# A change to a kernel

A Trainium2 kernel in raw Bass. Each change is traced through the code before it is run; then its result is given, and at the end why.

## The inputs

From the reference program:

~~~python
D_MODEL = 2048
BATCH = 1
SEQ = 256
DEPTH = 1
HEAD_DIM = 128
D_MIX = D_MODEL
GLA_HEADS = D_MIX // 2 // HEAD_DIM
GLA_DK = HEAD_DIM // 2
GLA_DV = HEAD_DIM
GLA_RANK = 16
GLA_TAU = 16.0
GLA_CHUNK = 64
FOX_HEADS = D_MIX // 4 // HEAD_DIM
FOX_BLOCK = 128
MEM_HEADS = 4
MEM_TOKENS = 256
N_OUT_HEADS = GLA_HEADS + FOX_HEADS + MEM_HEADS
D_FF = 4 * D_MODEL
EPS = 1e-6
N_MIXERS = 2
N_A_LAYERS = (DEPTH + N_MIXERS - 1) // N_MIXERS
N_B_LAYERS = DEPTH // N_MIXERS
HGRN_EXPAND = 128
HGRN_HEADS = D_MODEL // HGRN_EXPAND
HGRN_KEY_DIM = HGRN_HEADS * HGRN_EXPAND
HGRN_HEAD_V = D_MODEL // HGRN_HEADS
CHUNK = 64
CONV_WIDTH = 3
FFN_DIM = 5632
_drawn_inputs = setup_inputs
def setup_inputs(seed=0):
    out = dict(first_inputs(seed))
    for name, value in second_inputs(seed + 1).items():
        if name != "x":
            out[name + "_2"] = value
    return out
def setup_inputs(seed=0):
    import zlib
    import numpy as np
    out = dict(_drawn_inputs(seed))
    spreads = {}
    factors = {'fox_q_norm_g': 8.0,
     'fox_k_norm_g': 8.0,
     'mem_norm_g': 6.067,
     'mem_q_norm_g': 8.0,
     'mem_k_norm_g': 8.0,
     'out_norm_g': 4.189,
     'hgrn_gnorm_2': 141.343,
     'norm_pre_mix_2': 15.488,
     'norm_post_mix_2': 29.932,
     'norm_pre_ffn_2': 4.294,
     'norm_post_ffn_2': 77.729,
     'mlp_norm_g': 3.337}
    for name, (base, spread) in spreads.items():
        noise = np.random.default_rng([zlib.crc32(name.encode()), seed]).standard_normal(out[name].shape)
        drawn = base * np.exp(spread * noise) if base else spread * noise
        out[name] = __import__('jax').numpy.asarray(drawn.astype(out[name].dtype))
    for name, factor in factors.items():
        out[name] = (out[name] * factor).astype(out[name].dtype)
    return out
~~~

## The kernel

This version passes the check below. Parts that the changes do not touch are left out, as marked.

~~~python
from contextlib import ExitStack
import itertools
import numpy as np
import concourse.bass as bass
from concourse import mybir
F32 = mybir.dt.float32
F32R = mybir.dt.float32r
BF16 = mybir.dt.bfloat16
U8 = mybir.dt.uint8
ALU = mybir.AluOpType
ACT = mybir.ActivationFunctionType
AX = mybir.AxisListType
P = 128
T = 256
TT = T // P
D = 2048
KC = D // P
COLS = 512
RAW_SLOTS = 6
AHEAD = 5
WARM = 12
BY_TURNS = [(2 * pair + side, t) for pair in range(4) for t in range(2) for side in range(2)]
DFF = 4 * D
FF_BLOCKS = DFF // D
FFN = 5632
FFN_BLOCKS = FFN // COLS
HEADS4 = 4
GROUPS = D // COLS
LEVELS = 7
BLOCK = 32
SMALL = 5
EPS = 1e-6
HEAD_DIM = 128
GLA_DK = 64
GLA_TAU = 16.0
NEG = -1e30
GQ, GK, GV, GG, GA, FQ, FK, FV, FG, FF, MQ, MG = (
    0, 512, 1024, 2048, 3072, 3088, 3600, 4112, 4624, 5136, 5140, 5652)
VEC = {}
_at = 0
for _name, _n in [("mem_g", KC), ("attn_g", KC), ("out_g", KC), ("mlp_g", KC), ("premix_g", KC),
                  ("preffn_g", KC), ("gla_b", 4), ("fox_b", 1), ("even", 4), ("odd", 4), ("all_even", 1), ("minus_odd", 1),
                  ("fq_g", 1), ("fk_g", 1), ("mq_g", 1),
                  ("mk_g", 1), ("hgrn_g", 1), ("lb", 2 * KC), ("conv", 2 * FFN // P * 3)]:
    VEC[_name] = (_at, _n)
    _at += _n
VECS = _at
MEM_SET, X_SET, MLP_SET, PREMIX_SET, PREFFN_SET = range(5)
O_EVENT = {2: 1, 3: 2, 0: 3, 1: 4}
class Job:
    def __init__(self, kind, act, weight, rows, col, needs, buf, start, offset=0):
        self.kind, self.act, self.weight, self.rows, self.col = kind, act, weight, tuple(rows), col
        self.needs, self.buf, self.start, self.offset = needs, buf, start, offset
        self.width = COLS if kind == "tokens" else T
        self.per = 1024 // self.width
        self.windows = len(self.rows) // self.per
        self.end = start + self.windows - 1
    def chunk(self, i):
        return self.rows[i] - self.offset
class Plan:
    def __init__(self):
        self.jobs, self.early, self.late, self.windows = [], {}, {}, 0
        self.splits = {}
        self.halves = ()
    def job(self, kind, act, weight, col, rows=range(KC), needs=None, offset=0):
        j = Job(kind, act, weight, rows, col, needs, len(self.jobs) % 2, self.windows, offset)
        self.jobs.append(j)
        self.windows += j.windows
        return j
    def put(self, w, name, *args):
        self.late.setdefault(w, []).append((name, *args))
    def put_early(self, w, name, *args):
        self.early.setdefault(w, []).append((name, *args))
EVENTS = {
    "act_split": dict(high_made=1, low_made=1),
    "stat_in": dict(in_squared=1, mean_square=1, rstd_in=1),
    "constants": {},
    "masks": {},
    "diagonal_rstd": dict(diag_made=1),
    "rows": dict(rows_done=1, rows_ready=1),
    "copy_job": dict(copied=1),
    "sigmoid_gate": dict(sigmoid_gated=1),
# ... lines 83 to 119 left out
    "q_sigmoid": dict(gate_sigmoid=1),
    "q_make": dict(hgrn_ready=1),
    "hgrn_diagonal": dict(scored=1, diagonal=1),
    "hgrn_level": dict(scored=1, keys_stepped=1, stepped=1, picked=1),
    "hgrn_keys": dict(keys_set=1),
    "hgrn_spread": dict(spread=1),
    "hgrn_across": dict(scored=1, across=1),
    "hgrn_attend": dict(attended=1),
    "m_part": dict(m_set=1),
    "m_join": dict(m_added=1),
    "m_square": dict(m_squared=1),
    "m_gain": dict(m_gained=1),
    "post_stat": dict(mean_square=1, rstd=1),
    "post_add": dict(h_added=1),
    "out_add": dict(h_added=1),
    "conv_mid": dict(conv_mid=1),
    "conv_side": dict(conv_out=1),
    "gate_sigmoid": dict(gate_sigmoid=1),
    "gate_mul": dict(gate_made=1),
    "y_mul": dict(y_made=1),
    "y_split": dict(y_high=1, y_low=1),
    "last_add": dict(m_added=1),
    "last_square": dict(m_squared=1),
    "last_gain": dict(m_gained=1),
    "last_stat": dict(mean_square=1, rstd=1),
    "last_out": {},
    "m_first": dict(m_set=1),
    "m_add": dict(m_added=1),
}
KINDS = sorted({k for e in EVENTS.values() for k in e})
EMPTIES = {"copy_job": "copied", "sigmoid_gate": "sigmoid_gated", "silu_gate": "silu_gated",
           "head_norm": "head_normed", "join": "joined", "add_to_h": "h_added",
           "add_u": "h_added", "m_part": "m_set", "m_join": "m_added", "m_gain": "m_gained",
           "m_first": "m_set", "m_add": "m_added", "last_add": "m_added"}
def feature_job(p, act, weight, col, needs, to, scaled):
    for half in (0, 1):
        j = p.job("features", act, weight, col + half * T, needs=needs)
        p.put_early(j.end, "join", j.buf, to, half)
    if scaled:
        p.put_early(j.end, "scale", to)
    return j
def plan_inputs(p):
    mv = p.job("tokens", "B", "w_mem_kv", COLS, needs=("low_made", MEM_SET))
    mk = p.job("tokens", "B", "w_mem_kv", 0, needs=("low_made", MEM_SET))
    for i in range(KC // 2):
        p.put_early(i - AHEAD, "act_split", "mem", i)
        p.put_early(9 + i, "act_split", "x", i)
    p.put(20, "constants")
    p.put(39, "masks")
# ... lines 169 to 184 left out
    for name, col in (("fq", FQ), ("fk", FK), ("fv", FV), ("fg", FG), ("mq", MQ), ("mg", MG), ("gq", GQ),
                      ("gk", GK), ("gv0", GV), ("gv1", GV + COLS), ("gg0", GG), ("gg1", GG + COLS)):
# ... lines 187 to 197 left out
        elif name in ("fv", "gv0", "gv1"):
            p.put_early(j.end, "copy_job", j.buf, {"fv": "vf", "gv0": "gv0", "gv1": "gv1"}[name], "x")
        elif name in ("fg", "mg"):
# ... lines 201 to 204 left out
        for step in range(HEADS4 + 2):
# ... lines 206 to 208 left out
        end = start + 2 * HEADS4 + 2
# ... lines 210 to 218 left out
    for half, (start, gated) in enumerate(((100, 104), (109, 112))):
# ... lines 220 to 224 left out
def plan_out(p):
    late, whole = range(8, KC), list(range(8, KC)) + list(range(8))
    last = None
    for c, rows in ((1, late), (0, whole), (1, range(8)), (2, whole), (3, whole)):
        j = last = p.job("tokens", "B", "w_out", c * COLS, rows=rows, needs=("o_low", None))
        p.put_early(j.end, "add_to_h", j.buf, c)
        if rows is not late:
            plan_turn(p, j.end + 2, c, "mlp_g", "A")
    return last
def plan_turn(p, w, c, vector, to):
    for i in (2 * c, 2 * c + 1):
        p.put(w, "h_turn", i)
        p.put(w, "h_split", vector, to, i)
    p.put(w, "h_square", c)
    if c == GROUPS - 1:
        p.put(w, "h_stat")
# ... lines 241 to 255 left out
        needs = ("low_made", PREMIX_SET) if g == 0 else None
# ... lines 257 to 282 left out
        p.put(base + 48, "o_turn", "hgrn", g)
def plan_hgrn_out(p):
    for c, rows in ((1, range(12)), (0, range(KC)), (1, range(12, KC)), (2, range(KC)), (3, range(KC))):
        j = p.job("tokens", "B", "hgrn_w_out", c * COLS, rows=rows, needs=("o_low", "hgrn"))
        if rows == range(12):
            p.put_early(j.end, "m_part", j.buf, c)
            continue
        if rows == range(12, KC):
            p.put_early(j.end, "m_join", j.buf, c)
            p.put(j.end, "m_square", None, c)
            p.put(j.end + 1, "m_gain", None, c)
            continue
        p.put_early(j.end, "m_square", j.buf, c)
        if c < 3:
            p.put_early(j.end, "m_gain", j.buf, c)
    end = p.windows - 1
    p.put_early(end, "post_stat")
    for step, added, split in ((end, range(0, 4), (0, 1)), (end + 1, (4, 5), (2, 3)), (end + 2, (6, 7), (4, 5)),
                               (end + 3, (), (6, 7))):
        if step == end + 2:
            p.put_early(step, "m_gain", j.buf, 3)
        for i in added:
            p.put_early(step, "post_add", i)
            p.put_early(step, "h_turn", i)
        for i in split:
            p.put_early(step, "h_split", "preffn_g", "A", i)
    for w in range(end, end + 3):
        p.splits[w] = []
    p.splits[end + 3] = range(end + AHEAD, end + AHEAD + 4)
    for c in range(GROUPS):
        p.put(end + 1 + c, "h_square", c)
    p.put(end + 5, "h_stat")
    p.put(end + 5, "diagonal_rstd", "h")
    p.put_early(end + 8, "rows")
def plan_ffn(p):
    def up(which, b):
        needs = ("low_made", PREFFN_SET) if b == 0 else None
        j = feature_job(p, "A", "ffn_w_in", b * COLS + (FFN if which == "value" else 0), needs, "z", True)
        later = 2 if which == "value" and 0 < b < FFN_BLOCKS - 1 else 0
        p.put(j.end, "conv_mid", which, b)
        p.put(j.end + 1 + later, "conv_side", which, b)
        if which == "gate":
            p.put(j.end + 2, "gate_sigmoid")
            p.put(j.end + 3, "gate_mul")
        else:
            last = 1 if b == FFN_BLOCKS - 1 else 0
            p.put(j.end + 1 + 2 * later + last, "y_mul")
            p.put(j.end + 2 + 2 * later + last, "y_split", b)
    banks = {}
    def down(blocks):
        rows = [4 * b + k for b in blocks for k in range(4)]
        for c in range(GROUPS):
            j = p.job("tokens", "B", "ffn_w_out", c * COLS, rows=rows, needs=("y_low", None))
            if blocks[0] == 0:
                p.put_early(j.end, "m_first", j.buf, c)
            elif blocks[-1] < FFN_BLOCKS - 1 or c < 2:
                p.put_early(j.end, "m_add", j.buf, c)
            if blocks[-1] == FFN_BLOCKS - 1 and c < 2:
                p.put_early(j.end, "m_square", None, c)
                p.put_early(j.end, "m_gain", None, c)
            banks[c] = j.buf
    up("gate", 0)
    up("value", 0)
    for b in range(1, FFN_BLOCKS):
        up("gate", b)
        up("value", b)
        down([b - 1])
    down([FFN_BLOCKS - 1])
    p.halves = range(p.windows - 4, p.windows)
    add, square, gain, stat, result = "last_add", "last_square", "last_gain", "last_stat", "last_out"
    for what in ((add, 0, 2), (square, 0, 2), (add, 0, 3), (square, 0, 3), (gain, 0, 2), (gain, 0, 3), (stat, 0),
                 (add, 1, 2), (square, 1, 2), (result, 0, 0), (gain, 1, 2), (add, 1, 3), (square, 1, 3),
                 (result, 0, 1), (gain, 1, 3), (stat, 1), (result, 0, 2), (result, 0, 3),
                 (result, 1, 0), (result, 1, 1), (result, 1, 2), (result, 1, 3)):
        if what[0] == add:
            name, t, c = what
            what = (name, banks[c] if t == 1 else None, t, c, banks[c])
        p.put_early(p.windows - 1, *what)
PLAN = Plan()
plan_inputs(PLAN)
plan_out(PLAN)
plan_mlp(PLAN)
plan_hgrn(PLAN)
HGRN_END = PLAN.windows
plan_hgrn_out(PLAN)
FFN_START = PLAN.windows
plan_ffn(PLAN)
WINDOW = [(j, k) for j in PLAN.jobs for k in range(j.windows)]
WIDE = list(itertools.accumulate(int(j.kind == "features") for j, k in WINDOW))
assert len(WINDOW) == PLAN.windows and max(max(PLAN.early), max(PLAN.late)) < PLAN.windows
class Counts:
    def __init__(self):
        self.n = {}
    def at(self, kind, ahead=0):
        return self.n.get(kind, 0) + ahead
    def add(self, name):
        for kind, by in EVENTS[name].items():
            self.n[kind] = self.n.get(kind, 0) + by
def low_splits():
    at = {}
    for w in range(-AHEAD, PLAN.windows):
        for s in PLAN.splits.get(w, (w + AHEAD,)):
            if s < PLAN.windows:
                late = int(s >= AHEAD and WINDOW[s - AHEAD][0].kind == "features")
                at.setdefault(w + late, []).append(s)
    return {w: sorted(splits) for w, splits in at.items()}
def walk(counts, window, split, stage, splits=None):
    for w in range(-AHEAD, PLAN.windows):
        if w >= 0:
# ... lines 392 to 402 left out
    counts, held, at = Counts(), [[], []], {}
# ... lines 404 to 406 left out
    def stage(w, name, *args):
        if name in EMPTIES and args[0] is not None:
            buf = args[0]
            at[held[buf][seen[buf]]] = (EMPTIES[name], counts.at(EMPTIES[name], 1))
            seen[buf] += 1
# ... lines 412 to 414 left out
EMPTIED = emptied()
def build(nc, d, out):
    ctx = ExitStack()
    with ctx:
        def sb(name, shape, dt=F32):
            return ctx.enter_context(nc.sbuf_tensor(name, shape, dt))
        def sem(name):
            return ctx.enter_context(nc.semaphore(name))
# ... lines 423 to 427 left out
        H = sb("H", [P, TT, D])
        M = sb("M", [P, TT, D])
# ... lines 430 to 434 left out
        R = sb("R", [P, T])
# ... lines 436 to 439 left out
        half = sb("half", [P, 8])
        sums = sb("sums", [P, 8])
        col_sums = sb("col_sums", [P, TT, GROUPS])
        in_sums = {n: sb(f"in_sums_{n}", [P, TT]) for n in ("mem", "x")}
        msq = sb("msq", [P, 8])
# ... lines 445 to 452 left out
        J = [ctx.enter_context(nc.psum_tensor(f"job{b}", [P, 2, COLS], F32)) for b in range(2)]
        att = ctx.enter_context(nc.psum_tensor("att", [P, 4, COLS], F32))
# ... lines 455 to 482 left out
        junk = slots[:, 9, 0:COLS]
# ... lines 484 to 487 left out
        post_g = a2(6)
        z_conv, y_gate, y_value, y_sig, y = a_slot(0), a_slot(1), a_slot(2), a_slot(3), a_slot(4)
        JOIN = {"u0": a_slot(0), "u1": a_slot(1), "f0": hg["f"][0], "f1": hg["f"][1], "q": hg["q"], "z": z_conv,
                "gla_q": gla["q"], "gla_k": gla["KS"]}
        def V(name, i=0, n=1):
            at, size = VEC[name]
            return vec[:, at + i:at + i + n]
        def m_block(c, last):
            if last:
                return M[:, :, c * COLS:(c + 1) * COLS]
            return by_token(a_slot(c))
        raw_loaded = [sem(f"raw_loaded{i}") for i in range(RAW_SLOTS)]
        high_ready, low_ready, window_done = sem("high_ready"), sem("low_ready"), sem("window_done")
# ... lines 501 to 505 left out
        post_g_loaded, stored = sem("post_g_loaded"), sem("stored")
# ... lines 507 to 510 left out
        S = {k: sem(k) for k in KINDS}
        def wait(engine, counts, kind, ahead=1):
            value = counts.at(kind, ahead)
            if value > 0:
                engine.wait_ge(S[kind], value)
        def hview(ap, m):
            return ap.rearrange("p (n two m) -> p n two m", two=2, m=m)
        def crossed(slot, start, n, m):
            base = slots[:, slot, start:start + n]
            return bass.AP(base.tensor, base.offset, [list(base.ap[0]), [2 * m, n // (2 * m)], [1024 + m, 2], [1, m]])
        def block_totals(slot, at, step, n, m):
            base = slots[:, slot, at:at + 1]
            return bass.AP(base.tensor, base.offset, [list(base.ap[0]), [2 * m, n // (2 * m)], [step, 2], [0, m]])
        def o_first(who, g):
            return {"gla0": 0, "gla1": 4, "fox": 8, "mem": 12, "hgrn": 4 * (g or 0)}[who]
        def conv_w(which, b, x, tap):
            at = VEC["conv"][0] + tap + 3 * (x + 4 * b) + (FFN // P * 3 if which == "value" else 0)
            return vec[:, at:at + 1]
# ... lines 529 to 531 left out
        def _(sp):
            def memory(i):
                sp.dma_start(in_t["mem"][:, 2 * i:2 * i + 2, :],
                             d["mem_t"][:, 2 * i:2 * i + 2, :]).then_inc(in_loaded["mem"][i], 16)
            def load(w):
                if w >= RAW_SLOTS:
                    sp.wait_ge(low_ready, w - RAW_SLOTS + 1)
                sp.dma_start(raw[:, w % RAW_SLOTS, :], d["weights"][w]).then_inc(raw_loaded[w % RAW_SLOTS], 16)
# ... lines 540 to 545 left out
            for w in range(6, PLAN.windows):
# ... lines 547 to 571 left out
                elif w == HGRN_END + 10:
                    sp.wait_ge(S["picked"], LEVELS * GROUPS)
                    sp.dma_start(post_g, d["post_mix_g"].partition_broadcast(P)).then_inc(post_g_loaded, 16)
                elif w == FFN_START + 40:
                    sp.wait_ge(S["m_gained"], GROUPS)
                    sp.dma_start(post_g, d["post_ffn_g"].partition_broadcast(P)).then_inc(post_g_loaded, 16)
            for i in range(TT * GROUPS):
                sp.wait_ge(out_ready, i + 1)
                t, c = divmod(i, GROUPS)
                cols = slice(c * COLS, (c + 1) * COLS)
                sp.dma_start(out[t * P:(t + 1) * P, cols], H[:, t, cols]).then_inc(stored, 16)
            sp.wait_ge(stored, 16 * TT * GROUPS)
        @block.gpsimd
        def _(pool):
            n = Counts()
            pool.memset(half[:, :], -0.5).then_inc(pool_set, 1)
            pool.memset(ones[:, :], 1.0).then_inc(ones_set, 1)
            pool.wait_ge(pool_set, 1)
            def stage(w, name, *a):
                if name in ("stat_in", "h_stat"):
                    to, kind = (rstd_in[a[0]], "rstd_in") if name == "stat_in" else (rstd_in["h"], "rstd_h")
                    wait(pool, n, "mean_square")
                    if name == "h_stat":
                        wait(pool, n, "diag_made", 0)
                        wait(pool, n, "silu_gated", 0)
                        wait(pool, n, "h_added", 0)
                    nc.gpsimd.tensor_tensor(to[:, :], msq[:, 0:TT], half[:, 0:TT], ALU.pow).then_inc(S[kind], 1)
                elif name == "last_stat":
                    t = slice(a[0], a[0] + 1)
                    wait(pool, n, "mean_square")
                    nc.gpsimd.tensor_tensor(rstd[:, t], msq[:, t], half[:, t], ALU.pow).then_inc(S["rstd"], 1)
                elif name in ("head_norm", "o_norm", "post_stat"):
                    cols = TT if name == "post_stat" else 8
                    wait(pool, n, "mean_square")
                    wait(pool, n, "o_ready", 0)
                    wait(pool, n, "head_normed", 0)
# ... lines 608 to 610 left out
        @block.tensor
        def _(pe):
            n = Counts()
            waited = {}
            def once(kind, value):
                if value > waited.get(kind, 0):
                    waited[kind] = value
                    pe.wait_ge(S[kind], value)
            def window(w):
                job, k = WINDOW[w]
                if job.kind == "features":
                    wide(w).then_inc(wide_done, 1)
                    if k % 2:
                        narrow(w - 1).then_inc(window_done, 1)
                        narrow(w).then_inc(window_done, 1)
                    return
                if w not in PLAN.halves:
                    products(w, range(TT)).then_inc(window_done, 1)
                    return
                mm = products(w, (0,))
                if w == PLAN.halves[-1]:
                    mm.then_inc(half_done, 1)
                    for again in PLAN.halves:
                        products(again, (1,)).then_inc(window_done, 1)
            def first_of(w):
                job, k = WINDOW[w]
                if k == 0 and job in EMPTIED:
                    once(*EMPTIED[job])
            def chunks_of(w):
                job, k = WINDOW[w]
                if job.needs and job.needs[0] == "y_low":
                    return [job.rows[job.per * k + cc] % 8 for cc in range(job.per)]
                return [job.chunk(job.per * k + cc) for cc in range(job.per)]
# ... lines 644 to 678 left out
            def wide(w):
                job, k = WINDOW[w]
                first_of(w)
                pe.wait_ge(high_ready, w + 1)
                for cc, c in enumerate(chunks_of(w)):
                    activations(w, cc)
                    for x in range(TT):
                        cols = slice(cc * T + x * P, cc * T + (x + 1) * P)
                        mm = nc.tensor.matmul(J[job.buf][:, x, :], w_high[:, w % AHEAD, cols],
                                              act_both[job.act][:, c, :, :].rearrange("p a t -> p (a t)"),
                                              start=k == 0 and cc == 0, stop=False, skip_group_check=True)
                return mm
            def narrow(w):
                job, k = WINDOW[w]
                ends = k == job.windows - 1
                pe.wait_ge(low_ready, w + 1)
                for cc, c in enumerate(chunks_of(w)):
                    for x in range(TT):
                        cols = slice(cc * T + x * P, cc * T + (x + 1) * P)
                        mm = nc.tensor.matmul(J[job.buf][:, x, T:2 * T], w_low[:, w % AHEAD, cols],
                                              act_high[job.act][:, c, :], start=False,
                                              stop=ends and cc == job.per - 1, skip_group_check=True)
                return mm
# ... lines 702 to 714 left out
            def head_turn(src, event_in, event_out):
                pe.wait_ge(const_loaded, 32)
                wait(pe, n, event_in, 0)
                wait(pe, n, "head_out", 0)
                wait(pe, n, "o_low", 0)
                for h in range(HEADS4):
                    for t in range(TT):
                        at = h * T + t * P
                        mm = nc.tensor.transpose(att[:, 2 + at // COLS, at % COLS:at % COLS + P],
                                                 src[:, t * COLS + h * P:t * COLS + (h + 1) * P], ident[:, :])
                mm.then_inc(S[event_out], 1)
            def rows():
                pe.wait_ge(ones_set, 1)
                wait(pe, n, "diag_made", 0)
                for kind in ("low_made", "stepped", "across"):
                    wait(pe, n, kind, 0)
                nc.tensor.matmul(att[:, 1, 0:T], ones[:, :], diag[:, :, :].rearrange("p t c -> p (t c)"),
                                 start=True, stop=True).then_inc(S["rows_done"], 1)
            def small_product():
                wait(pe, n, "small_low", 0)
                wait(pe, n, "low_made", 0)
                for c in range(KC):
                    for wt, a in ((small_high, act_high["A"]), (small_high, act_low["A"]),
                                  (small_low, act_high["A"])):
                        mm = nc.tensor.matmul(att[:, 0, 0:T], wt[:, c // 2, c % 2 * P:(c % 2 + 1) * P], a[:, c, :],
                                              start=c == 0 and a is act_high["A"] and wt is small_high,
                                              stop=c == KC - 1 and wt is small_low)
                mm.then_inc(S["small_done"], 1)
            def decay_product():
                pe.wait_ge(small_loaded, 32)
                wait(pe, n, "small_out", 0)
                wait(pe, n, "rows_ready", 0)
                for f in range(4):
                    mm = nc.tensor.matmul(att[:, f // 2, (f % 2) * T:(f % 2 + 1) * T], w2[:, f * P:(f + 1) * P],
                                          ga_sb[0:32, :], start=True, stop=True)
                mm.then_inc(S["decay_done"], 1)
# ... lines 751 to 768 left out
            def turn_probs(who, h):
                wait(pe, n, "probs", 0)
                wait(pe, n, "probs_t", 0)
                for i in range(TT):
                    for j in range(i + 1 if who == "fox" else TT):
                        mm = nc.tensor.transpose(att[:, 1, (2 * i + j) * P:(2 * i + j + 1) * P],
                                                 probs[:, i, j * P:(j + 1) * P], ident[:, :])
                mm.then_inc(S["probs_turned"], 1)
# ... lines 777 to 790 left out
            def gla_head(x, head, tokens):
                at = (head // 2) * T
                lanes = slice(GLA_DK * (head % 2), GLA_DK * (head % 2) + GLA_DK)
                return x[lanes, at + tokens.start:at + tokens.stop]
# ... lines 795 to 824 left out
            def gla_across():
                wait(pe, n, "stepped", 0)
                for head in range(8):
                    at = (head // 2) * P
                    mm = nc.tensor.matmul(att[:, head % 2, at:at + P], gla_head(gla["KS"], head, slice(0, P)),
                                          gla_head(gla["QP"], head, slice(P, T)), start=True, stop=True)
                mm.then_inc(S["scored"], 1)
# ... lines 832 to 850 left out
            def hgrn_diagonal():
                wait(pe, n, "hgrn_ready", 0)
                wait(pe, n, "across", 0)
                wait(pe, n, "rows_ready", 0)
                for x in range(2 * HEADS4):
                    for b in range(P // BLOCK):
                        tok = slice(x * P + b * BLOCK, x * P + (b + 1) * BLOCK)
                        mm = nc.tensor.matmul(att[b * BLOCK:(b + 1) * BLOCK, 0, x * BLOCK:(x + 1) * BLOCK],
                                              hg["kk"][:, tok], hg["q"][:, tok], start=True, stop=True)
                mm.then_inc(S["scored"], 1)
# ... lines 861 to 885 left out
            def hgrn_across():
                wait(pe, n, "stepped", 0)
                wait(pe, n, "picked", 0)
                for direction in (0, 1):
                    for h in range(HEADS4):
                        keys = slice(h * T + direction * P, h * T + (direction + 1) * P)
                        queries = slice(h * T + (1 - direction) * P, h * T + (2 - direction) * P)
                        mm = nc.tensor.matmul(att[:, direction, h * P:(h + 1) * P], hg["KS"][direction][:, keys],
                                              hg["QP"][direction][:, queries], start=True, stop=True)
                mm.then_inc(S["scored"], 1)
# ... lines 896 to 935 left out
        def _(act):
            n = Counts()
            steps = [0]
            def done(ins):
                steps[0] += 1
                ins.then_inc(act_self, 1)
                act.wait_ge(act_self, steps[0])
# ... lines 943 to 959 left out
            def stage(w, name, *a):
# ... lines 961 to 1114 left out
                elif name == "hgrn_keys":
                    wait(act, n, "keys_stepped", 0)
                    wait(act, n, "f_ready", 0)
                    wait(act, n, "mean_square", 0)
                    wait(act, n, "scored", 0)
                    m = 1 << a[0]
# ... lines 1121 to 1126 left out
                elif name == "join":
                    buf, to, half_ = a
                    act.wait_ge(window_done, w + 1)
                    if to in ("u0", "u1"):
                        wait(act, n, "u_squared", -1)
# ... lines 1132 to 1151 left out
                elif name == "f_sigmoid":
                    direction = a[0]
                    f, k = hg["f"][direction], hg["KS"][direction]
                    wait(act, n, "scaled", 0)
                    wait(act, n, "scored", 0)
                    done(nc.scalar.activation(k, f, ACT.Sigmoid, scale=-1.0))
                    nc.scalar.activation(f, f, ACT.Sigmoid).then_inc(S["f_sigmoid"], 1)
                elif name == "q_sigmoid":
                    wait(act, n, "scaled", 0)
                    wait(act, n, "silu_gated", 0)
                    nc.scalar.activation(hg["sig"], hg["q"], ACT.Sigmoid).then_inc(S["gate_sigmoid"], 1)
                elif name == "m_part":
                    buf, c = a
                    act.wait_ge(window_done, w + 1)
                    wait(act, n, "scored", 0)
                    nc.scalar.activation(m_block(c, False), J[buf][:, :, :], ACT.Copy).then_inc(S["m_set"], 1)
                elif name == "m_square":
                    buf, c = a
                    last = n.at("m_gained") >= GROUPS
                    act.wait_ge(window_done, w + 1)
                    wait(act, n, "mean_square", 0)
                    wait(act, n, "attended", 0)
                    wait(act, n, "h_squared", 0)
                    wait(act, n, "m_squared", 0)
                    if buf is None:
                        wait(act, n, "m_added", 0)
                    for t in range(TT):
                        src = J[buf][:, t, :] if buf is not None else m_block(c, last)[:, t, :]
                        ins = nc.scalar.activation(junk, src, ACT.Square, accum_out=col_sums[:, t, c:c + 1])
                        if t == 0:
                            done(ins)
                    ins.then_inc(S["m_squared"], 1)
                elif name == "last_square":
                    t, c = a
                    wait(act, n, "m_added", 0)
                    wait(act, n, "m_squared", 0)
                    nc.scalar.activation(junk, m_block(c, True)[:, t, :], ACT.Square,
                                         accum_out=col_sums[:, t, c:c + 1]).then_inc(S["m_squared"], 1)
                elif name == "conv_mid":
                    which, b = a
                    wait(act, n, "scaled", 0)
                    wait(act, n, "y_made", 0)
                    to = y_gate if which == "gate" else y_value
                    for x in range(4):
                        ins = nc.scalar.activation(to[:, x * T:(x + 1) * T], z_conv[:, x * T:(x + 1) * T], ACT.Copy,
# ... lines 1197 to 1202 left out
                elif name == "y_split":
                    b = a[0]
                    wait(act, n, "y_made", 0)
                    act.wait_ge(window_done, w)
                    at = 4 * (b % 2)
                    nc.scalar.activation(act_high["B"][:, at:at + 4, :], by_feature(y), ACT.Copy)\
                        .then_inc(S["y_high"], 1)
                elif name == "m_first":
                    buf, c = a
                    act.wait_ge(window_done, w + 1)
                    nc.scalar.activation(m_block(c, True), J[buf][:, :, :], ACT.Copy).then_inc(S["m_set"], 1)
                elif name == "constants":
                    constants()
                elif name == "masks":
                    masks()
            def masks():
                act.wait_ge(masks_loaded, 32)
                act.wait_ge(const_loaded, 32)
                nc.scalar.activation(ident16[:, :], ident[:, :], ACT.Copy).then_inc(consts16, 1)
                nc.scalar.activation(causal16[:, :, :], causal_raw, ACT.Copy).then_inc(consts16, 1)
                nc.scalar.activation(sibling[:, :, :], sibling_raw, ACT.Copy).then_inc(sibling_ready, 1)
                for b in range(P // BLOCK):
                    rows_ = slice(b * BLOCK, (b + 1) * BLOCK)
                    ins = nc.scalar.activation(sibling_block[rows_, :, :], sibling_raw[rows_, 0:SMALL, rows_], ACT.Copy)
                ins.then_inc(sibling_ready, 1)
            def constants():
                act.wait_ge(lb_step, 1)
                nc.scalar.activation(lb[:, :], lb[:, :], ACT.Exp).then_inc(lb_exp, 1)
# ... lines 1231 to 1235 left out
        def _(dve):
            n = Counts()
            steps = [0]
            def done(ins):
                steps[0] += 1
                ins.then_inc(dve_self, 1)
                dve.wait_ge(dve_self, steps[0])
            def split(w, s):
                if s == 0:
                    for half_, made, signal in ((slice(0, COLS), first_high, first_low),
# ... lines 1246 to 1251 left out
                if s >= AHEAD:
                    dve.wait_ge(window_done, s - AHEAD + 1)
                nc.vector.tensor_tensor(w_low[:, s % AHEAD, :], raw[:, s % RAW_SLOTS, :],
                                        w_high[:, s % AHEAD, :].bitcast(F32), ALU.subtract).then_inc(low_ready, 1)
            heads8 = lambda ap: ap.rearrange("p (x c) -> p x c", c=P)
            bcast8 = lambda ap: ap.unsqueeze(2).to_broadcast([P, 8, P])
            R4 = R[:, :].unsqueeze(1).to_broadcast([P, 4, T])
            def mean_square(src, cols, size):
                nc.vector.tensor_scalar(msq[:, 0:cols], src, 1.0 / size, EPS, ALU.mult, ALU.add)\
                    .then_inc(S["mean_square"], 1)
            def column_stat():
                done(nc.vector.tensor_reduce(sums[:, 0:TT], col_sums[:, :, :], AX.X, ALU.add))
                mean_square(sums[:, 0:TT], TT, D)
# ... lines 1265 to 1267 left out
            def step_blocks(ap, m, side):
                return hview(ap, m)[:, :, side, :]
            def total(ap, m, side, width):
                return hview(ap, m)[:, :, side, m - 1:m].to_broadcast([P, width // (2 * m), m])
            def stage(w, name, *a):
# ... lines 1273 to 1279 left out
                            act_high[k][:, c, :].bitcast(F32), ALU.mult, ALU.subtract)
                    ins.then_inc(S["low_made"], 1)
                elif name == "stat_in":
                    wait(dve, n, "in_squared")
                    wait(dve, n, "rstd", 0)
                    mean_square(in_sums[a[0]][:, :], TT, D)
                elif name == "h_stat":
                    wait(dve, n, "h_squared", 0)
                    wait(dve, n, "rstd", 0)
                    column_stat()
                    wait(dve, n, "rstd_h")
                    done(nc.vector.tensor_tensor(rstd2[:, :], rstd_in["h"][:, :], rstd_in["h"][:, :], ALU.mult))
                elif name == "post_stat":
                    wait(dve, n, "m_squared", 0)
                    wait(dve, n, "rstd", 0)
                    wait(dve, n, "rstd_h", 0)
                    column_stat()
                elif name == "diagonal_rstd":
                    wait(dve, n, "rstd_h" if a[0] == "h" else "rstd_in", 0)
                    wait(dve, n, "rows_done", 0)
                    for t in range(TT):
                        ins = nc.vector.tensor_scalar(diag[:, t, :], ident[:, :], rstd_in[a[0]][:, t:t + 1], None,
                                                      ALU.mult)
                    ins.then_inc(S["diag_made"], 1)
                elif name == "h_split":
                    vector, to, i = a
                    bank = i % 4
                    wait(dve, n, "high_made")
                    for c in range(2):
# ... lines 1309 to 1497 left out
                elif name == "add_to_h":
                    buf, c = a
                    dve.wait_ge(window_done, w + 1)
                    dve.wait_ge(h_loaded, 32)
                    wait(dve, n, "h_added", 0)
                    hh = H[:, :, c * COLS:(c + 1) * COLS]
                    nc.vector.tensor_tensor(hh, J[buf][:, :, :], hh, ALU.add).then_inc(S["h_added"], 1)
                elif name == "add_u":
                    buf, c = a
                    dve.wait_ge(window_done, w + 1)
                    wait(dve, n, "h_added", 0)
                    wait(dve, n, "rstd_h", 0)
# ... lines 1510 to 1537 left out
                elif name == "kk_make":
                    wait(dve, n, "f_ready", 0)
                    wait(dve, n, "attended", 0)
                    nc.vector.tensor_tensor(hg["kk"], hg["KS"][0], hg["KS"][1], ALU.add).then_inc(S["kk_made"], 1)
                elif name == "q_make":
                    wait(dve, n, "gate_sigmoid", 0)
                    wait(dve, n, "f_ready", 0)
                    wait(dve, n, "attended", 0)
                    wait(dve, n, "across", 0)
                    done(nc.vector.tensor_tensor(hg["q"], hg["q"], hg["sig"], ALU.mult))
# ... lines 1548 to 1550 left out
                elif name == "m_join":
                    buf, c = a
                    dve.wait_ge(window_done, w + 1)
                    wait(dve, n, "m_set", 0)
                    mm = m_block(c, False)
                    nc.vector.tensor_tensor(mm, J[buf][:, :, :], mm, ALU.add).then_inc(S["m_added"], 1)
                elif name == "m_add":
                    buf, c = a
                    dve.wait_ge(window_done, w + 1)
                    wait(dve, n, "m_set", 0)
                    wait(dve, n, "m_added", 0)
                    mm = m_block(c, True)
                    nc.vector.tensor_tensor(mm, J[buf][:, :, :], mm, ALU.add).then_inc(S["m_added"], 1)
                elif name == "m_gain":
                    buf, c = a
                    last = n.at("m_gained") >= GROUPS
                    wait(dve, n, "m_squared", 0)
                    dve.wait_ge(post_g_loaded, 32 if last else 16)
                    wait(dve, n, "scored", 0)
                    to = m_block(c, last)
                    gain = post_g[:, c * COLS:(c + 1) * COLS].unsqueeze(1).to_broadcast([P, TT, COLS])
                    nc.vector.tensor_tensor(to, J[buf][:, :, :] if buf is not None else to, gain, ALU.mult)\
                        .then_inc(S["m_gained"], 1)
                elif name == "post_add":
                    i, x = a[0], slice(a[0] * T, (a[0] + 1) * T)
                    wait(dve, n, "rstd", 0)
                    wait(dve, n, "m_gained", 0)
                    dve.wait_ge(S["turned"], KC)
                    for t in range(TT):
                        hh = H[:, t, x]
                        ins = nc.vector.scalar_tensor_tensor(
                            hh, m_block(i // 2, False)[:, t, (i % 2) * T:(i % 2 + 1) * T], rstd[:, t:t + 1], hh,
                            ALU.mult, ALU.add)
                    ins.then_inc(S["h_added"], 1)
                elif name == "last_add":
                    _, t, c, bank = a
                    if t == 0:
                        dve.wait_ge(half_done, 1)
                    else:
                        dve.wait_ge(window_done, PLAN.windows - (2 if c == 2 else 0))
                    wait(dve, n, "m_added", 0)
                    mm = m_block(c, True)[:, t, :]
                    nc.vector.tensor_tensor(mm, J[bank][:, t, :], mm, ALU.add).then_inc(S["m_added"], 1)
                elif name == "last_gain":
                    t, c = a
                    wait(dve, n, "m_added", 0)
                    wait(dve, n, "conv_mid", 0)
                    dve.wait_ge(post_g_loaded, 32)
                    nc.vector.tensor_tensor(gained(c)[:, t, :], m_block(c, True)[:, t, :],
                                            post_g[:, c * COLS:(c + 1) * COLS], ALU.mult).then_inc(S["m_gained"], 1)
                elif name == "last_stat":
                    t = slice(a[0], a[0] + 1)
                    rstd_at[a[0]] = n.at("rstd", 1)
                    wait(dve, n, "m_squared", 0)
                    done(nc.vector.tensor_reduce(sums[:, t], col_sums[:, t, :], AX.X, ALU.add))
                    nc.vector.tensor_scalar(msq[:, t], sums[:, t], 1.0 / D, EPS, ALU.mult, ALU.add)\
                        .then_inc(S["mean_square"], 1)
                elif name == "last_out":
                    t, c = a
                    dve.wait_ge(S["rstd"], rstd_at[t])
                    wait(dve, n, "m_gained", 0)
                    wait(dve, n, "turned", 0)
                    hh = H[:, t, c * COLS:(c + 1) * COLS]
# ... lines 1614 to 1647 left out
            def step(qp, ks, f, m, direction):
                ahead, behind = (1, 0) if direction == 0 else (0, 1)
                q = step_blocks(qp, m, ahead)
                k = step_blocks(ks, m, behind)
                nc.vector.tensor_tensor(q, q, total(f, m, behind, 1024), ALU.mult)
                nc.vector.tensor_tensor(k, k, total(f, m, ahead, 1024), ALU.mult)
            def double(f, m):
                dve.wait_ge(S["stepped"], n.at("stepped", 1))
                t = hview(f, m)
                done(nc.vector.tensor_tensor(t[:, :, 1, m - 1:m], t[:, :, 0, m - 1:m], t[:, :, 1, m - 1:m],
                                             ALU.mult))
# ... lines 1659 to 1678 left out
def kernel(**inputs):
# ... lines 1680 to 1682 left out
    def columns(v):
        return v.reshape(-1, P).T
    def on_rows(v, rows, height=P):
        out = np.zeros((height,) + v.shape[1:], v.dtype)
        out[rows] = v
        return out
# ... lines 1689 to 1714 left out
    for w, (job, k) in enumerate(WINDOW):
# ... lines 1716 to 1719 left out
    def turned(v):
        return v.T.reshape(KC, P, T).transpose(1, 0, 2)
# ... lines 1722 to 1733 left out
    d = {k: nc.dram_tensor("in_" + k, v.shape, mybir.dt.from_np(v.dtype), kind="ExternalInput").ap()
         for k, v in arrays.items()}
    out = nc.dram_tensor("out", (T, D), F32, kind="ExternalOutput").ap()
# ... lines 1737 to 1740 left out
~~~

## The check

Each version is built for the chip and then run in the instruction-level simulator with its race detector on. The run must end, and the outputs must be finite and agree with the reference within bounds. A version can fail by a data race, a semaphore race, a deadlock, NaN or inf, wrong values, a read of memory that it has not written, or a refusal by the build. The simulator fills memory that was never written with NaN and refuses most reads of bytes that still belong to an earlier tile.

## Change 1, to the kernel above

~~~diff
--- before.py
+++ after.py
@@ -51,10 +51,13 @@
     def __init__(self, kind, act, weight, rows, col, needs, buf, start, offset=0):
         self.kind, self.act, self.weight, self.rows, self.col = kind, act, weight, tuple(rows), col
         self.needs, self.buf, self.start, self.offset = needs, buf, start, offset
+        self.step, self.second = 1, False
         self.width = COLS if kind == "tokens" else T
         self.per = 1024 // self.width
         self.windows = len(self.rows) // self.per
         self.end = start + self.windows - 1
+    def at(self, k):
+        return self.start + k * self.step
     def chunk(self, i):
         return self.rows[i] - self.offset
 class Plan:
@@ -67,6 +70,10 @@
         self.jobs.append(j)
         self.windows += j.windows
         return j
+    def weave(self, a, b):
+        a.step = b.step = 2
+        b.start, b.second = a.start + 1, True
+        a.end, b.end = (j.at(j.windows - 1) for j in (a, b))
     def put(self, w, name, *args):
         self.late.setdefault(w, []).append((name, *args))
     def put_early(self, w, name, *args):
@@ -129,6 +136,7 @@
     "m_join": dict(m_added=1),
     "m_square": dict(m_squared=1),
     "m_gain": dict(m_gained=1),
+    "post_part": {},
     "post_stat": dict(mean_square=1, rstd=1),
     "post_add": dict(h_added=1),
     "out_add": dict(h_added=1),
@@ -151,9 +159,11 @@
            "head_norm": "head_normed", "join": "joined", "add_to_h": "h_added",
            "add_u": "h_added", "m_part": "m_set", "m_join": "m_added", "m_gain": "m_gained",
            "m_first": "m_set", "m_add": "m_added", "last_add": "m_added"}
-def feature_job(p, act, weight, col, needs, to, scaled):
-    for half in (0, 1):
-        j = p.job("features", act, weight, col + half * T, needs=needs)
+def feature_job(p, act, weight, col, needs, to, scaled, woven=False):
+    halves = [p.job("features", act, weight, col + half * T, needs=needs) for half in (0, 1)]
+    if woven:
+        p.weave(*halves)
+    for half, j in enumerate(halves):
         p.put_early(j.end, "join", j.buf, to, half)
     if scaled:
         p.put_early(j.end, "scale", to)
@@ -292,32 +302,36 @@
             p.put(j.end, "m_square", None, c)
             p.put(j.end + 1, "m_gain", None, c)
             continue
-        p.put_early(j.end, "m_square", j.buf, c)
         if c < 3:
+            p.put_early(j.end, "m_square", j.buf, c)
             p.put_early(j.end, "m_gain", j.buf, c)
     end = p.windows - 1
+    p.put(end - 2, "post_part")
+    p.put_early(end, "m_gain", j.buf, 3)
+    p.put_early(end, "m_square", j.buf, 3)
     p.put_early(end, "post_stat")
-    for step, added, split in ((end, range(0, 4), (0, 1)), (end + 1, (4, 5), (2, 3)), (end + 2, (6, 7), (4, 5)),
-                               (end + 3, (), (6, 7))):
-        if step == end + 2:
-            p.put_early(step, "m_gain", j.buf, 3)
-        for i in added:
-            p.put_early(step, "post_add", i)
-            p.put_early(step, "h_turn", i)
-        for i in split:
-            p.put_early(step, "h_split", "preffn_g", "A", i)
+    add, turn, split = "post_add", "h_turn", "h_split"
+    for step, what in ((end, ((add, 0), (turn, 0), (add, 1), (turn, 1), (add, 2), (turn, 2), (split, 0), (add, 3), (split, 1))),
+                       (end + 1, ((turn, 3), (add, 4), (turn, 4), (split, 2))),
+                       (end + 2, ((add, 5), (turn, 5), (split, 3), (add, 6), (turn, 6))),
+                       (end + 3, ((split, 4), (add, 7), (turn, 7), (split, 5))),
+                       (end + 4, ((split, 6), (split, 7)))):
+        for name, i in what:
+            p.put_early(step, name, *(("preffn_g", "A", i) if name == split else (i,)))
     for w in range(end, end + 3):
         p.splits[w] = []
-    p.splits[end + 3] = range(end + AHEAD, end + AHEAD + 4)
+    p.splits[end + 3] = range(end + AHEAD, end + AHEAD + 2)
+    p.splits[end + 4] = range(end + AHEAD + 2, end + AHEAD + 5)
     for c in range(GROUPS):
-        p.put(end + 1 + c, "h_square", c)
-    p.put(end + 5, "h_stat")
-    p.put(end + 5, "diagonal_rstd", "h")
+        p.put(end + 3 + c, "h_square", c)
+    p.put(end + 6, "h_stat")
+    p.put(end + 6, "diagonal_rstd", "h")
     p.put_early(end + 8, "rows")
 def plan_ffn(p):
     def up(which, b):
         needs = ("low_made", PREFFN_SET) if b == 0 else None
-        j = feature_job(p, "A", "ffn_w_in", b * COLS + (FFN if which == "value" else 0), needs, "z", True)
+        j = feature_job(p, "A", "ffn_w_in", b * COLS + (FFN if which == "value" else 0), needs, "z", True,
+                        woven=p.windows == FFN_START)
         later = 2 if which == "value" and 0 < b < FFN_BLOCKS - 1 else 0
         p.put(j.end, "conv_mid", which, b)
         p.put(j.end + 1 + later, "conv_side", which, b)
@@ -367,7 +381,8 @@
 plan_hgrn_out(PLAN)
 FFN_START = PLAN.windows
 plan_ffn(PLAN)
-WINDOW = [(j, k) for j in PLAN.jobs for k in range(j.windows)]
+AT = {j.at(k): (j, k) for j in PLAN.jobs for k in range(j.windows)}
+WINDOW = [AT[w] for w in range(PLAN.windows)]
 WIDE = list(itertools.accumulate(int(j.kind == "features") for j, k in WINDOW))
 assert len(WINDOW) == PLAN.windows and max(max(PLAN.early), max(PLAN.late)) < PLAN.windows
 class Counts:
@@ -620,7 +635,9 @@
                 job, k = WINDOW[w]
                 if job.kind == "features":
                     wide(w).then_inc(wide_done, 1)
-                    if k % 2:
+                    if job.step == 2 and k == job.windows - 1:
+                        narrow(w).then_inc(window_done, 1)
+                    elif job.second if job.step == 2 else k % 2:
                         narrow(w - 1).then_inc(window_done, 1)
                         narrow(w).then_inc(window_done, 1)
                     return
@@ -1289,11 +1306,17 @@
                     column_stat()
                     wait(dve, n, "rstd_h")
                     done(nc.vector.tensor_tensor(rstd2[:, :], rstd_in["h"][:, :], rstd_in["h"][:, :], ALU.mult))
+                elif name == "post_part":
+                    wait(dve, n, "m_squared", 0)
+                    done(nc.vector.tensor_reduce(sums[:, 0:TT], col_sums[:, :, 0:GROUPS - 1], AX.X, ALU.add))
+                    done(nc.vector.tensor_scalar(sums[:, TT:2 * TT], sums[:, 0:TT], 1.0 / D, EPS, ALU.mult, ALU.add))
                 elif name == "post_stat":
                     wait(dve, n, "m_squared", 0)
                     wait(dve, n, "rstd", 0)
                     wait(dve, n, "rstd_h", 0)
-                    column_stat()
+                    nc.vector.scalar_tensor_tensor(msq[:, 0:TT], col_sums[:, :, GROUPS - 1], 1.0 / D,
+                                                   sums[:, TT:2 * TT], ALU.mult, ALU.add)\
+                        .then_inc(S["mean_square"], 1)
                 elif name == "diagonal_rstd":
                     wait(dve, n, "rstd_h" if a[0] == "h" else "rstd_in", 0)
                     wait(dve, n, "rows_done", 0)
~~~

### Trace

1. The diff, hunk by hunk.
   - `Job` gains `step`, `second` and `at(k)`. `Plan.weave` interleaves two jobs, so window numbers of the two J buffers alternate.
   - `EVENTS` gains `post_part` with no counts.
   - `feature_job` can weave its two halves.
   - `plan_hgrn_out`: for c=3, `m_gain` is placed before `m_square`, both early at `end`. `post_part` goes late at `end - 2`. `post_add`/`h_turn`/`h_split` are respaced, and so are `p.splits`, `h_square`, `h_stat` and `diagonal_rstd`.
   - `WINDOW` is built from `AT`.
   - PE `window`: the narrow schedule for woven jobs.
   - DVE: `post_part` writes `sums`, and `post_stat` writes `msq` from `col_sums[..., 3]` and `sums[:, 2:4]`.

2. Weave numbering. A feature job has `per = 1024 // 256 = 4` and 16 rows, hence 4 windows. With FS = `FFN_START`, job a takes FS, FS+2, FS+4, FS+6 and job b takes FS+1, FS+3, FS+5, FS+7. `a.end` = FS+6 and `b.end` = FS+7. `AT` covers every number once. Only the first `up` call has `p.windows == FFN_START`. This closes.

3. Does `window_done` stay in window order? FS emits only wide. FS+1 (`second`) emits narrow(FS), narrow(FS+1). FS+2 and FS+3 do the same, then FS+4 and FS+5. FS+6 has k=3 and emits its own narrow, and so does FS+7. Each window increments exactly once, in order. The `join` of a at FS+6 waits for FS+7, which narrow(FS+6) supplies. Each narrow writes `J[job.buf]` of its own job. Closed.

4. Can the moved splits deadlock? Let E = `end` = FS-1.
   - `low_splits` puts s=E+5 at E+3 (window E is a tokens window). It delays E+6 to E+4, and E+7, E+8, E+9 to E+5, since windows E+1 onward are feature windows.
   - The last of these waits `window_done >= E+5`, that is FS+3 finished. FS+2 and FS+3 need chunks 4 to 7, which come from `h_split` 2 and 3, queued at E+1 and E+2.
   - Slots for s up to E+4 were filled earlier, which covers windows through FS+3.
   - On the printed lines no cycle appears. The bodies of `activations` and `h_turn` are partly left out.

5. The turn banks: `bank = i % 4`. Turn 4 reuses bank 0 and comes after split 0. Turn 5 follows split 1, turn 6 follows split 2, and turn 7 follows split 3. The plan order respects reuse. The waits inside `h_turn` are left out, so nothing further is claimed.

6. `post_part`: `sums` is [P, 8], and the slices 0:2 and 2:4 fit.
   - It waits `m_squared` with count 3 (c = 1, 0, 2), so columns 0 to 2 of `col_sums` are written.
   - Both instructions use `done`, so each result has landed before the next read. Then `(sum/D + EPS) + last/D` equals the old formula.
   - In `post_stat`, the scalar_tensor_tensor has a [P, 2] strided SBUF input, a float immediate and a [P, 2] SBUF tensor. These are plain operands. It follows `m_square` c=3 in the plan, so its `m_squared` wait is 4. Closed.

7. `m_gain` for c=3: is `J[j.buf]` complete when DVE reads it? The code waits:
   `wait(dve, n, "m_squared", 0)`, `dve.wait_ge(post_g_loaded, ...)`, `wait(dve, n, "scored", 0)`.
   - There is no `window_done` wait. For c=0 and c=2, the preceding `m_square` has `act.wait_ge(window_done, w + 1)`, and `m_gain` waits for that square's count, so completion is inherited.
   - Before the change, c=3 inherited it as well: the square was at E, giving a count of 4.
   - Now `m_gain` comes first. `Counts` holds 3 for `m_squared`, from c=1, 0, 2, so the wait is `m_squared >= 3`. That was met about eight windows earlier.

8. Does another DVE wait supply `window_done >= E+1`?
   - `split` has `dve.wait_ge(window_done, s - AHEAD + 1)`. The last one before E is s=E+4 at w=E-1, which waits for `window_done >= E`. That proves only window E-1.
   - `p.splits[E]` is empty, and s=E+5, the first split to wait for E+1, comes at E+3.
   - `post_part` waits only `m_squared >= 3`.
   - `post_g_loaded` comes from SP after `picked`, and `scored` comes from earlier PE work. Neither follows the last products.
   - The sibling stages `m_join` and `m_add` carry their own `window_done` wait, so window-entry code is not what orders DVE reads in the printed style. `walk` is partly left out.

9. Consequence at E. Job c=3 has `1024 // 512 = 2` chunks per window and 8 windows. PE is still accumulating the last two chunks into both banks of `J[j.buf]` at window E. DVE may read those banks at the same time, as soon as window E-1 is done. Semaphores alone order work between engines, and the Trainium skill's PSUM page says a TensorE write and a VectorE read of one bank × quadrant at once is a collision. This is an unordered read against a write of the same bytes. The values read may also be missing the last products.

10. A second pair: `m_square` c=3 on ACT reads the same J banks and waits for `window_done`, `mean_square`, `attended`, `h_squared` and `m_squared`, but not `m_gained`. `m_gain` no longer waits for that square. The same page counts reads against reads by two engines as a collision, so this pair is unordered as well.

11. A third pair: `EMPTIES` has `m_gain: "m_gained"`, so the next user of that buffer waits `m_gained >= 4`. `m_square` has no entry. Buffers alternate by job, so a takes c=2's buffer and b takes c=3's. Weaving lets b begin at FS+1 instead of FS+4, and `wide(FS+1)` starts with `start=True` over a bank that ACT may still be squaring. `post_stat` waits for the square on DVE, and FS depends on `post_add` through `rstd` and then on `h_split`. PE's need for those activations likely orders this pair. It is therefore not the finding.

12. `last = n.at("m_gained") >= GROUPS` becomes true in `m_square` c=3, but `last` is used only when `buf is None`. Harmless.

13. Weighing. The DVE read of `J[j.buf]` at E against the last window's matmuls is unordered by every printed wait. DVE reaches it right after window E-1, so overlap is expected. The ACT/DVE read pair is a second conflict in the same banks. Wrong values would only follow from the first fault. No deadlock or build refusal was found. The forecast is a data race on the job PSUM buffer.

Verdict before the run: it fails with a data race (chance of passing: 4 in 100).

### Result

The version failed with a data race.

~~~text
PsumBankConflict: PSUM bank conflict (core 0): DVE READ(job1) and the earlier PE WRITE(job1) both use PSUM bank 2, partitions 0-31, and nothing orders them: the earlier instruction is PE instruction #9927 and engine DVE is only synchronized with PE instructions through #9918.
Prior Instruction I-13200 :  PE Matmult out=[dt.float32@job1_set:[[1024, 128], [1, 512]]] in=[dt.float32r@w_high_set+1536:[[5120, 128], [1, 512]], dt.float32r@actB_set+7936:[[8192, 128], [1, 128]]] start_tensor_calc=False stop_tensor_calc=True tile_size=(128, 128) tile_position=(0, 0) 
Current Instruction I-25040 : DVE TensorTensor wait:S[scored]>=45 out=[dt.float32@slots_set+3072:[[10240, 128], [1, 1024]]] in=[dt.float32@job1_set:[[1024, 128], [1, 1024]], dt.float32@slots_set+7680:[[10240, 128], [0, 2], [1, 512]]] op=AluOpType.mult  update:S[m_gained]++1
~~~

## Trying a fix

Steps 7 to 9 found it: DVE reads `job1` in the `m_gain` for c=3, synchronized with PE through #9918 only, while #9927 writes that bank. Putting `m_gain` before `m_square` lost the inherited `window_done`. Square first also orders the pairs of steps 10 and 11.

~~~diff
--- before.py
+++ after.py
@@ -308,6 +308,6 @@
     end = p.windows - 1
     p.put(end - 2, "post_part")
+    p.put_early(end, "m_square", j.buf, 3)
     p.put_early(end, "m_gain", j.buf, 3)
-    p.put_early(end, "m_square", j.buf, 3)
     p.put_early(end, "post_stat")
     add, turn, split = "post_add", "h_turn", "h_split"
~~~

The square waits for `window_done` of the last window, and the gain then waits for `m_squared` at 4 instead of 3. So PE, ACT and DVE use the J banks in turn, and `m_gained` at 4 tells the next job that both reads are over. The weave, `post_part` and the respaced stages stay. No count total changes and no wait cycle is seen. The risk is a fault hidden so far in left-out lines such as `activations`, `h_turn` or `emptied`. Chance of passing: 80 in 100.

The patched version passed the check.

The pass confirms the forecast, and the patched version was not run on a chip. The patch cures the fault by putting the square back before the gain. It gives up only the gain-first order: the weave, `post_part`, the respaced stages and the gain's place at `end` stay. To keep gain first, `m_gain` would need its own `window_done` wait and `m_square` a wait for `m_gained`, and the next job's first product in that buffer would have to come after the square as well (step 11). The run did not test that or any hunk alone.

## Why change 1 failed

The deciding rule is in the message and the Trainium skill's PSUM page: a TensorE write and a VectorE read of one bank and quadrant must be ordered. Before the change the square stood at `end` and the gain at `end + 2`, so the gain's `m_squared` wait carried the square's `window_done`. By that page overlap raises `PSUM_COLLISION` and spoils data, and an early read also misses products. A chip could meet the same fault, since nothing holds the read back until the last products have landed (not run).

The trace in hindsight. The forecast was right. Steps 7 and 8 decided it, and the result settles that no hidden wait in `walk` protects this read. One sentence of step 13 is false: wrong values would not follow from the first fault alone, since the same PSUM page says that colliding reads of one bank and quadrant also return wrong data, which is step 10's pair. That pair is real in the printed waits, though the message does not name it. In the patched version the gain waits for the square, so the pair is gone. Step 11's pair rested on the left-out `activations`. In the patched version `m_gained` at 4 comes after both reads, so that pair no longer needs the chain named there. Step 4's absence of a cycle and step 5's bank reuse still rest on left-out bodies (`activations`, `h_turn`), and the pass agrees with both.

To carry over. When a stage that reads PSUM is moved ahead of another reader, recount its semaphore values and check that it still comes after the matmuls, by its own wait or through a count of another stage that waits for them, and that two engines cannot then read one bank and quadrant at once.
